# A change to a kernel

A Trainium2 kernel in raw Bass. Each change is traced through the code before it is run; then its result is given, and at the end why.

## The inputs

From the reference program:

~~~python
D_MODEL = 1024
BATCH = 1
SEQ = 512
DEPTH = 1
DEC_BATCH = 1
DEC_SEQ = 64
PAST_LEN = 512
CHUNK = 64
N_META = 16
RET_HEADS = 4
RET_DK = 64
RET_DV = 128
SWA_HEADS = 8
SWA_KV_HEADS = 2
SWA_HD = 64
WINDOW = 128
ROPE_THETA = 10000.0
N_GROUPS = 4
EXPERTS_PER_GROUP = 8
N_EXPERTS = N_GROUPS * EXPERTS_PER_GROUP
TOP_K_IN_GROUP = 2
EXPERT_FF = 256
EPS = 1e-6
NEG_INF = -1e30
RET_Q = RET_HEADS * RET_DK
RET_V = RET_HEADS * RET_DV
SWA_Q = SWA_HEADS * SWA_HD
SWA_KV = SWA_KV_HEADS * SWA_HD
MIX_WIDTH = RET_V + SWA_Q
IN_WIDTH = 2 * RET_Q + 2 * RET_V + SWA_Q + 2 * SWA_KV
SPLIT_POINTS = (RET_Q, 2 * RET_Q, 2 * RET_Q + RET_V, 2 * RET_Q + 2 * RET_V,
                2 * RET_Q + 2 * RET_V + SWA_Q, 2 * RET_Q + 2 * RET_V + SWA_Q + SWA_KV)
kernel_name = "hymba_retention_swa_hmoe_stream_step"
_drawn_inputs = setup_inputs
def setup_inputs(seed: int = 0) -> dict:
    key = jax.random.key(seed)
    ks = jax.random.split(key, 20)
    def nrm(k, shape, scale):
        return jax.random.normal(k, shape, jnp.float32) * scale
    return {
        "x_prompt": nrm(ks[0], (BATCH, SEQ, D_MODEL), 1.0),
        "x_sample": nrm(ks[1], (DEC_BATCH, DEC_SEQ, D_MODEL), 1.0),
        "cache_ret_state": nrm(ks[2], (DEPTH, DEC_BATCH, RET_HEADS, RET_DK, RET_DV), 0.1),
        "cache_swa_k": nrm(ks[3], (DEPTH, DEC_BATCH, WINDOW, SWA_KV_HEADS, SWA_HD), 1.0),
        "cache_swa_v": nrm(ks[4], (DEPTH, DEC_BATCH, WINDOW, SWA_KV_HEADS, SWA_HD), 1.0),
        "meta_tokens": nrm(ks[5], (N_META, D_MODEL), 1.0),
        "norm1_g": 1.0 + nrm(ks[6], (DEPTH, D_MODEL), 0.01),
        "w_in": nrm(ks[7], (DEPTH, D_MODEL, IN_WIDTH), D_MODEL ** -0.5),
        "q_norm_g": 1.0 + nrm(ks[8], (DEPTH, SWA_HD), 0.01),
        "k_norm_g": 1.0 + nrm(ks[9], (DEPTH, SWA_HD), 0.01),
        "ret_norm_g": 1.0 + nrm(ks[10], (DEPTH, RET_V), 0.01),
        "attn_sinks": nrm(ks[11], (DEPTH, SWA_HEADS), 0.5),
        "w_out": nrm(ks[12], (DEPTH, MIX_WIDTH, D_MODEL), MIX_WIDTH ** -0.5),
        "norm2_g": 1.0 + nrm(ks[13], (DEPTH, D_MODEL), 0.01),
        "w_group": nrm(ks[14], (DEPTH, D_MODEL, N_GROUPS), D_MODEL ** -0.5),
        "w_expert": nrm(ks[15], (DEPTH, D_MODEL, N_EXPERTS), D_MODEL ** -0.5),
        "w_gate": nrm(ks[16], (DEPTH, N_EXPERTS, D_MODEL, EXPERT_FF), D_MODEL ** -0.5),
        "w_up": nrm(ks[17], (DEPTH, N_EXPERTS, D_MODEL, EXPERT_FF), D_MODEL ** -0.5),
        "w_down": nrm(ks[18], (DEPTH, N_EXPERTS, EXPERT_FF, D_MODEL), EXPERT_FF ** -0.5),
    }
def setup_inputs(seed=0):
    import zlib
    import numpy as np
    out = dict(_drawn_inputs(seed))
    spreads = {}
    factors = {'norm1_g': 3.028,
     'q_norm_g': 8.0,
     'k_norm_g': 5.223,
     'ret_norm_g': 2.754,
     'attn_sinks': 8.0,
     'norm2_g': 3.124}
    for name, (base, spread) in spreads.items():
        noise = np.random.default_rng([zlib.crc32(name.encode()), seed]).standard_normal(out[name].shape)
        drawn = base * np.exp(spread * noise) if base else spread * noise
        out[name] = __import__('jax').numpy.asarray(drawn.astype(out[name].dtype))
    for name, factor in factors.items():
        out[name] = (out[name] * factor).astype(out[name].dtype)
    return out
~~~

## The kernel

This version passes the check below. Parts that the changes do not touch are left out, as marked.

~~~python
from contextlib import ExitStack
import numpy as np
import concourse.bass as bass
from concourse import mybir
ALU = mybir.AluOpType
ACT = mybir.ActivationFunctionType
F32 = mybir.dt.float32
F32R = mybir.dt.float32r
I32 = mybir.dt.int32
AX_X = mybir.AxisListType.X
P = 128
D = 1024
KD = D // P
SEQ, DEC, NMETA = 512, 64, 16
T_TOK = SEQ + DEC
T_ALL = T_TOK + NMETA
NT = 5
TAIL = 4
# ... lines 19 to 21 left out
QH, HD = 8, 64
# ... lines 23 to 26 left out
NG, EPG = 4, 8
NE = NG * EPG
NPAIR = NE // 2
FF = 256
CAP = 64
LEVELS = T_TOK // CAP
PER_LEVEL = 17
EPS = 1e-6
NEG = -1e30
OFF = 64.0
C_RQK, C_RV, C_RG, C_SQ, C_SKV = 0, 512, 1024, 1536, 2048
CHUNKS = [(C_SKV, 256), (C_SQ, 512), (C_RQK, 512), (C_RV, 512), (C_RG, 512)]
SKV, SQ, RQK, RV, RG = range(5)
RING = 4
OUT_K = [4, 5, 6, 7, 0, 1, 2, 3]
ORDER = [TAIL, 0, 1, 2, 3]
# ... lines 43 to 61 stand in the diff
    for n in range(len(UNITS)):
        s = u0 + n
        before[s + 1].append(("norm", n))
        before[s + 2].insert(0, ("pT", n))
        after[s + 2].append(("value", n))
        after[s].append(("score", n))
    for i, t in enumerate(ORDER):
        after[KD * RG + i].append(("rT", t))
    for par in range(2):
        after[KD * RG + NT + par].append(("meta_state", par))
    tail = [[] for _ in range(len(RUNITS) + 3)]
    for m, (t, par) in enumerate(RUNITS):
        if m > 1:
            tail[m].append(("rn", m - 2))
        if m:
            tail[m].append(("ro", m - 1))
        tail[m].append(("ra", m))
        if m > 1:
            tail[m].append(("rm", m - 2))
# ... lines 81 to 87 stand in the diff
    tail[-1].append(("states_out",))
    for t in range(NT):
        s = KD * (OUT0 + 1) + t
        after[s].append(("square", 0, t))
        after[s].append(("hT", 0, t))
        after[s + 1].append(("logit", 0, t))
    order = []
    for s in range(slots):
        if s == lone:
            for x in tail[lone - first:]:
                order += x
        order += before[s] + [("piece", s // KD, s % KD)] + after[s]
    for t in range(NT):
        order += [("evict", OUT0 + 1, t), ("square", 1, t), ("hT", 1, t)]
        if t:
            order.append(("logit", 1, t - 1))
    order.append(("logit", 1, NT - 1))
    free, held, steps = [0, 1, 2], {}, []
    last = {"kT": "kT", "qT": "qT", "rT": "rT", "meta_state": "meta_state", "score": "value", "ra": "rm",
            "hT": "logit"}
    unit = {"score": "u", "norm": "u", "pT": "u", "value": "u", "ra": "r", "ro": "r", "rn": "r", "rm": "r"}
    for x in order:
# ... lines 110 to 113 left out
        steps.append(x + (bank,))
        if kind in last.values() and key in held:
            free.append(held.pop(key))
    return steps
def rows_of(t):
    return P if t < TAIL else DEC + NMETA
def out_rows(t):
    return P if t < TAIL else DEC
def constants():
    p = np.arange(P)
    at, cols = {}, []
    def put(name, a):
# ... lines 126 to 128 left out
        cols.append(a)
# ... lines 130 to 139 left out
    half = HD // 2
# ... lines 141 to 146 left out
    step = np.stack([p, np.where(p < DEC, p, p - DEC)], 0)[..., None] + 1.0
# ... lines 148 to 153 left out
    put("token", np.where(tok < T_TOK, tok, 0))
    put("expert_row0", np.tile(np.arange(NE) * CAP, (P, 1)))
    put("pair_row0", np.tile(np.arange(NE) % 2 * CAP, (P, 1)))
    return np.ascontiguousarray(np.concatenate(cols, 1)), at
def root_steps(eng, step, x, tmp):
    u, y, a = tmp[:, 0], tmp[:, 1], tmp[:, 2]
    step(eng.tensor_scalar(y.bitcast(I32), x.bitcast(I32), -0.5, float(0x5F1FFFF9), ALU.mult, ALU.add))
    step(eng.tensor_tensor(a, y, y, ALU.mult))
    step(eng.tensor_tensor(a, a, x, ALU.mult))
    step(eng.tensor_scalar(a, a, -0.703952253, 0.703952253 * 2.38924456, ALU.mult, ALU.add))
# ... lines 164 to 166 left out
    step(eng.tensor_scalar(a, u, 0.375, -1.25, ALU.mult, ALU.add))
    step(eng.tensor_tensor(a, a, u, ALU.mult))
    step(eng.tensor_scalar(a, a, 1.875, None, ALU.add))
    step(eng.tensor_tensor(y, a, y, ALU.mult))
    return y
def stream_step(nc, consts, x_prompt, x_sample, cache_ret_state, cache_swa_k, cache_swa_v,
# ... lines 173 to 178 left out
    hn_d = nc.dram_tensor("hn_d", [T_TOK, D], F32, kind="Internal").ap()
    y_d = nc.dram_tensor("y_d", [LEVELS * NE * CAP, D], F32, kind="Internal").ap()
# ... lines 181 to 186 left out
    with ExitStack() as ctx:
        def sb(name, shape, dt=F32):
            return ctx.enter_context(nc.sbuf_tensor(name, shape, dt))
# ... lines 190 to 204 left out
        qk_g = sb("qk_g", [P, 2, HD])
        sinks = sb("sinks", [P, QH])
        w_router = sb("w_router", [P, KD, NG + NE])
        small = sb("small", [P, 160])
# ... lines 209 to 217 stand in the diff
        ssq = sb("ssq", [P, 8])
        attn = ExitStack()
        def sba(name, shape, dt=F32):
            return attn.enter_context(nc.sbuf_tensor(name, shape, dt))
        state_p = sba("state_p", [P, 2, RDV])
        state_s = sba("state_s", [P, 2, RDV])
        rope_g = sba("rope_g", [P, 2, 2, NT, HD])
        rqk = sba("rqk", [P, NT, 512])
        rv = sba("rv", [P, NT, 512])
        gate = sba("gate", [P, NT, 512])
        sk = sba("sk", [P, NT, P])
        sv = sba("sv", [P, NT, P])
        rT = sba("rT", [P, 4, T_ALL])
# ... lines 231 to 239 left out
        h_sq = squares[:, :, :].rearrange("p a n -> p (a n)")[:, 0:512]
# ... lines 241 to 246 left out
        mix_lo = sba("mix_lo", [P, 4, T_ALL], F32R)
        with nc.sbuf_tensor("sq", [P, NT, 4, 2, HD], F32) as sq:
            pass
        mix_hi = sba("mix_hi", [P, NT * 512], F32R)[:, 0:4 * T_ALL].rearrange("p (j n) -> p j n", j=4)
        xT_hi = sba("xT_hi", [P, KD, T_ALL], F32R)
        xT_lo = sba("xT_lo", [P, KD, T_ALL], F32R)
        w_raw = sba("w_raw", [P, RING, 512])
        w_hi = sba("w_hi", [P, RING, 512], F32R)
        w_lo = sba("w_lo", [P, RING, 512], F32R)
# ... lines 256 to 258 left out
        xg = rows
        y_sb = sb("y_sb", [P, 2, D])
        xgT = sb("xgT", [P, 2, KD, P])
        glu = sb("glu", [P, 3, FF])
# ... lines 263 to 271 stand in the diff
        r32 = sb("r32", [P, NT, NG, EPG])
# ... lines 273 to 279 stand in the diff
        row_k = sb("row_k", [P, 2 * NT])
        row_l = sb("row_l", [P, 2 * NT])
        lvl_a = sb("lvl_a", [P, 2 * NT])
        lvl_b = sb("lvl_b", [P, 2 * NT])
# ... lines 284 to 302 left out
        raw_in = [sem(f"raw_in{s}") for s in range(RING)]
        hi_done = sem("hi_done")
        split = sem("split")
        piece_used = sem("piece_used")
# ... lines 307 to 313 left out
        acc_free = sem("acc_free")
# ... lines 315 to 320 left out
        raw_sq = sem("raw_sq")
        raw_sq_used = sem("raw_sq_used")
        posted = sem("posted")
        k_ps = sem("k_ps")
        q_ps = sem("q_ps")
        r_ps = sem("r_ps")
        mix_clear = sem("mix_clear")
# ... lines 328 to 409 left out
        kv_out = sem("kv_out")
        STEPS = plan()
        nth = {}
        for kind in {x[0] for x in STEPS}:
            for i, x in enumerate(y for y in STEPS if y[0] == kind):
                nth[x[:-1]] = i + 1
# ... lines 416 to 421 left out
        def _(sp):
# ... lines 423 to 430 left out
            def load_piece(src, width, i, s, first):
                if not first:
                    sp.wait_ge(split, i - RING + 1)
                sp.dma_start(w_raw[:, s, 0:width], src).then_inc(raw_in[s], 16)
            for c, (col, width) in enumerate(CHUNKS):
                if c == 0:
                    for k in range(KD):
                        load_piece(w_in_v[:, k, col:col + width], width, k, k % RING, k < RING)
                    continue
                with sp.Fori(0, KD // RING) as r:
                    for s in range(RING):
                        k = r * RING + s
                        load_piece(w_in_v[:, bass.ds(k, 1), col:col + width].rearrange("p o n -> p (o n)"),
                                   width, k + KD * c, s, False)
            for n in range(2):
                for j, k in enumerate(OUT_K):
                    load_piece(w_out_v[:, k, n * 512:n * 512 + 512], 512, KD * (len(CHUNKS) + n) + j,
                               j % RING, False)
# ... lines 449 to 452 left out
            sp.wait_ge(kv_out, 16 * 6)
            sp.wait_ge(st_out, 16 * 4)
            def load_pair(p, u, first):
                if not first:
                    sp.wait_ge(gu_ps, p - 1)
                for e in range(2):
                    for m, v in enumerate((gate_v, up_v)):
                        sp.dma_start(w_moe[:, u, e, m, :], v[bass.ds(p * 2 + e, 1)].rearrange("o p n -> p (o n)")
                                     ).then_inc(gu_in[u], 16)
                if not first:
# ... lines 463 to 468 left out
            with sp.Fori(1, NPAIR // 2) as i:
# ... lines 470 to 472 left out
            n_most = sp.value_load(most_i[0:1, 0:1], min_val=0, max_val=T_TOK)
            with sp.If(n_most > CAP):
                sp.wait_ge(y_ps, NPAIR)
                with sp.Fori(1, LEVELS) as lv:
                    with sp.Fori(0, NPAIR) as p:
                        it = (lv - 1) * NPAIR + p
                        sp.wait_ge(L_y, it + 1)
                        for e in range(2):
                            for m, v in enumerate((gate_v, up_v, down_v)):
# ... lines 482 to 494 left out
        def _(pool):
            rt = w_router[:, :, :]
            def alone():
                pool.sem_inc(pool_pass, 1)
            pool.dma_start(g2_both[:, :, :], norm2_g).then_inc(g_in, 16)
            pool.dma_start(retgT[:, :], ret_norm_g).then_inc(g_in, 16)
            pool.dma_start(qk_g[:, 0, :], q_norm_g.to_broadcast([P, HD])).then_inc(g_in, 16)
# ... lines 502 to 521 stand in the diff
                steps[0] += 1
                pool.wait_ge(root_step, steps[0])
            for m, b in [x[1:] for x in STEPS if x[0] == "ro"]:
                R = out_rows(RUNITS[m][0])
# ... lines 526 to 534 stand in the diff
                    alone()
                nc.gpsimd.tensor_copy(idx_now[:, u, :], idx[:, bass.ds(p, 1)]).then_inc(idx_c, 1)
                pool.wait_ge(idx_c, p + 1)
                if not first:
                    alone()
# ... lines 540 to 547 left out
            with pool.Fori(1, NPAIR // 2) as i:
# ... lines 549 to 551 left out
            n_most = pool.value_load(most_i[0:1, 0:1], min_val=0, max_val=T_TOK)
            with pool.If(n_most > CAP):
                pool.wait_ge(xg_ps, NPAIR)
                with pool.Fori(1, LEVELS) as lv:
                    pool.wait_ge(L_idx, lv)
                    alone()
                    with pool.Fori(0, NPAIR) as p:
                        it = (lv - 1) * NPAIR + p
                        pool.wait_ge(L_xt, it + 1)
                        alone()
                        nc.gpsimd.tensor_copy(idx_now[:, 0, :], idx[:, bass.ds(p, 1)]).then_inc(L_col, 1)
                        pool.wait_ge(L_col, it + 1)
                        alone()
# ... lines 565 to 567 left out
            def fetch(levels):
                for t in range(NT):
                    for k in range(2):
                        n = out_rows(t)
                        pool.indirect_dma_start(out=y_tok[0:n, t, k, :], out_offset=None,
                                                in_=y_d[0:levels * NE * CAP, :],
# ... lines 574 to 585 left out
        def _(pe):
# ... lines 587 to 593 left out
            for t in range(NT):
                pe.wait_ge(x_in[t], 16 if t < TAIL else 32)
                R = rows_of(t)
# ... lines 597 to 608 left out
            def piece(c, kk, b):
                n = KD * c + kk
                s = n % RING
                pe.wait_ge(split, n + 1)
                width = CHUNKS[c][1] if c < OUT0 else 512
                if c < OUT0:
                    a_hi, a_lo = xT_hi[:, kk, :], xT_lo[:, kk, :]
                elif kk < 4:
                    a_hi, a_lo = mix_hi[:, kk, :], mix_lo[:, kk, :]
                    if c == OUT0:
                        pe.wait_ge(mix_clear, 1)
                        pe.wait_ge(o_hi, len(UNITS) - 3 + kk)
                        pe.wait_ge(o_lo, len(UNITS) - 3 + kk)
                else:
                    a_hi, a_lo = xT_hi[:, kk - 4, :], xT_lo[:, kk - 4, :]
                    if c == OUT0 and kk == 4:
                        pe.wait_ge(rm_hi, len(RUNITS))
                        pe.wait_ge(rm_lo, len(RUNITS))
                for t in range(NT):
                    R = rows_of(t)
                    if kk == 0 and c > 0:
                        pe.wait_ge(acc_free, nth["evict", c - 1, t])
                    for j, (a, w) in enumerate(((a_hi, w_hi), (a_hi, w_lo), (a_lo, w_hi))):
                        l = mm(acc[0:R, t, 0:width], a[:, P * t:P * t + R], w[:, s, 0:width],
                               start=(kk == 0 and j == 0), stop=(kk == KD - 1 and j == 2))
                    if kk == KD - 1:
                        l.then_inc(acc_done, 1)
                    elif t == NT - 1:
                        l.then_inc(piece_used, 1)
                if kk == KD - 1:
                    pe.wait_ge(acc_done, NT * (c + 1))
                    pe.sem_inc(piece_used, 1)
            def kT(t, b):
                R = rows_of(t)
                take(b)
                pe.wait_ge(posted, nth["post", SKV, t])
# ... lines 645 to 650 left out
            def qT(t, b):
                R = rows_of(t)
                take(b)
                pe.wait_ge(posted, nth["post", SQ, t])
# ... lines 655 to 657 left out
                l.then_inc(q_ps, 1)
                busy[b] = [(qT_ev, nth["qT", t])]
            def rT_(t, b):
                R = rows_of(t)
                take(b)
                pe.wait_ge(posted, nth["post", RQK, t])
# ... lines 664 to 668 left out
            def score(i, b):
                t, g, hh = UNITS[i]
                take(b)
                pe.wait_ge(qT_ev, nth["qT", t])
# ... lines 673 to 729 left out
            def meta_state(par, b):
                take(b)
                pe.wait_ge(acc_free, nth["evict", RV, TAIL])
                pe.wait_ge(posted, nth["post", RQK, TAIL])
                outer(DEC, NMETA, TAIL, par, b)
                busy[b] = [(st_new, st_nth["meta_state", par])]
            def ret_scores(m, b):
# ... lines 737 to 740 left out
                pe.wait_ge(rT_ev, nth["rT", t])
# ... lines 742 to 776 left out
            def hid_T(n, t, b):
                R = out_rows(t)
                take(b)
                pe.wait_ge(acc_free, nth["evict", OUT0 + n, t])
# ... lines 781 to 785 left out
            def logit(n, t, b):
                R = out_rows(t)
                pe.wait_ge(hT_ev, nth["hT", n, t])
# ... lines 789 to 793 left out
            does = {"piece": piece, "kT": kT, "qT": qT, "rT": rT_, "score": score, "pT": probs_T,
# ... lines 795 to 842 left out
            def first_half(p, u, rnd, first):
                if not first:
                    pe.wait_ge(xg_ev, p)
                rows_T(p, u, rnd * 16 + 16).then_inc(xg_ps, 1)
                pe.wait_ge(xg_ev, p + 1)
                pe.wait_ge(gu_in[u], rnd * 64 + 64)
                gate_up(u, u, u).then_inc(gu_ps, 1)
            def second_half(p, u, rnd, first):
# ... lines 851 to 853 left out
                pe.wait_ge(dn_in[u], rnd * 32 + 32)
                if not first:
# ... lines 856 to 858 left out
            pe.wait_ge(acc_free, NT * (OUT0 + 2))
# ... lines 860 to 862 left out
            with pe.Fori(1, NPAIR // 2) as i:
# ... lines 864 to 869 left out
            n_most = pe.value_load(most_i[0:1, 0:1], min_val=0, max_val=T_TOK)
            with pe.If(n_most > CAP):
                pe.wait_ge(y_ev, NPAIR)
                pe.sem_inc(L_xt, 1)
                pe.sem_inc(L_y, 1)
                with pe.Fori(1, LEVELS) as lv:
                    pe.wait_ge(L_oh, lv)
                    find_rows().then_inc(L_ips, 1)
                    with pe.Fori(0, NPAIR) as p:
# ... lines 879 to 890 left out
        def _(act):
            af = nc.scalar.activation
            steps = [0]
            def step(ins):
                ins.then_inc(act_step, 1)
                steps[0] += 1
                act.wait_ge(act_step, steps[0])
            squared = [0]
# ... lines 899 to 906 left out
            for t in range(NT):
                R = rows_of(t)
# ... lines 909 to 913 left out
                step(af(rqk[0:R, 0:2, :].rearrange("p a n -> p (a n)"), x_sb[0:R, t, :], ACT.Square,
                        accum_out=ssq[0:R, t:t + 1]))
                for half in range(2):
                    n += 1
                    act.wait_ge(xt_part, n)
                    nc.scalar.copy(xT_hi[:, 4 * half:4 * half + 4, P * t:P * t + R],
                                   part[:, half, :, 0:R]).then_inc(xt_hi, 1)
            act.wait_ge(rstd_ready, 1)
            def evict(c, t, b):
                if c >= OUT0:
                    return
                R = rows_of(t)
                r1 = rstd1[0:R, t:t + 1]
                act.wait_ge(acc_done, NT * c + t + 1)
                if c == SKV:
                    af(sk[0:R, t, :], acc[0:R, t, 0:P], ACT.Copy, scale=r1)
                    af(sv[0:R, t, :], acc[0:R, t, P:2 * P], ACT.Copy, scale=r1).then_inc(acc_free, 1)
                    return
# ... lines 932 to 952 stand in the diff
                act.dma_start(v_shift[64:128, :, :], sv[0:64, 0:4, :]).then_inc(shift_in, 16)
                act.dma_start(v_shift[0:64, 1:4, :], sv[64:128, 0:3, :]).then_inc(shift_in, 16)
                act.dma_start(own[0:64, :, 0, :], sv[0:64, 0:4, :]).then_inc(shift_in, 16)
                act.dma_start(own[0:64, :, 1, :], sv[64:128, 0:4, :]).then_inc(shift_in, 16)
            def keys_out(b):
                act.wait_ge(posted, NT)
                for out_p, out_s, rows_, old in ((k_prompt, k_sample, sk, ck), (v_prompt, v_sample, sv, cv)):
                    op = out_p.rearrange("o b w g d -> (o b w) (g d)")
                    os = out_s.rearrange("o b w g d -> (o b w) (g d)")
                    act.dma_start(op, rows_[:, 3, :]).then_inc(kv_out, 16)
                    act.dma_start(os[DEC:, :], rows_[0:DEC, TAIL, :]).then_inc(kv_out, 16)
                    act.dma_start(os[0:WINDOW - DEC, :], old[DEC:, :]).then_inc(kv_out, 16)
            def kT(t, b):
                R = rows_of(t)
                act.wait_ge(k_ps, nth["kT", t])
                if t == TAIL:
                    nc.scalar.copy(skT[:, CACHE0:CACHE0 + P], side[:, b, P:2 * P])
                nc.scalar.copy(skT[:, P * t:P * t + R], side[:, b, 0:R]).then_inc(kT_ev, 1)
            def rT_(t, b):
                R = rows_of(t)
                act.wait_ge(r_ps, nth["rT", t])
                nc.scalar.copy(rT[:, :, P * t:P * t + R],
                               side[:, b, :].rearrange("p (j n) -> p j n", j=4)[:, :, 0:R]).then_inc(rT_ev, 1)
            def score(i, b):
                R = out_rows(UNITS[i][0])
                act.wait_ge(s_max, i + 1)
                for hl in range(2):
                    af(probs[0:R, b, hl, :], side[0:R, b, 256 * hl:256 * hl + KEYS], ACT.Exp,
                       scale=HD ** -0.5, bias=soft[0:R, b, 2 + hl:3 + hl], accum_out=soft[0:R, b, 4 + hl:5 + hl])
                af(soft[0:R, b, 8:10], soft[0:R, b, 6:8], ACT.Exp).then_inc(s_exp, 1)
            def probs_T(i, b):
                R = out_rows(UNITS[i][0])
                act.wait_ge(pT_ps, i + 1)
                nc.scalar.copy(probsT[:, b, 0, :, 0:R],
                               side[:, b, 0:2 * P].rearrange("p (j n) -> p j n", j=2)[:, :, 0:R])
                nc.scalar.copy(probsT[0:CH + NMETA, b, 1, :, 0:R],
                               side[0:CH + NMETA, b, 2 * P:].rearrange("p (j n) -> p j n", j=2)[:, :, 0:R]
                               ).then_inc(pT_ev, 1)
            def value(i, b):
# ... lines 992 to 994 left out
                if i == 0:
                    act.wait_ge(mix_clear, 1)
                nc.scalar.copy(mix_hi[:, 2 * g + hh, P * t:P * t + R], side[:, b, 0:R]).then_inc(o_hi, 1)
            def ret_out(m, b):
                R = out_rows(RUNITS[m][0])
                act.wait_ge(ro_ps, m + 1)
                af(squares[0:R, b, :], side[0:R, b, 2 * P:], ACT.Square).then_inc(ro_sq, 1)
            def ret_T(m, b):
# ... lines 1003 to 1005 left out
                nc.scalar.copy(xT_hi[:, par:4:2, P * t:P * t + R], part_r[:, b, :, 0:R]).then_inc(rm_hi, 1)
# ... lines 1007 to 1012 left out
            def square(n, t, b):
                R = out_rows(t)
                act.wait_ge(acc_free, nth["evict", OUT0 + n, t])
                act.wait_ge(ssq_clear, 2)
                if nth["square", n, t] > 1:
# ... lines 1018 to 1024 stand in the diff
                if kind in does:
                    does[kind](*args)
            act.wait_ge(rstd2_rdy, 1)
            for t in range(NT):
# ... lines 1029 to 1032 left out
                af(rows[0:R, b, :], x_sb[0:R, t, :], ACT.Copy, scale=rstd2[0:R, t:t + 1]).then_inc(hn_rows, 1)
# ... lines 1034 to 1036 left out
            step(af(r4b[:, :, :], r4[:, :, :], ACT.Exp))
            act.sem_inc(r_expd, 1)
            act.wait_ge(r_exp, 2)
            af(small[:, 20:25], small[:, 25:30], ACT.Exp).then_inc(r_expd, 1)
            def pair_out(p, u, rnd, first):
                act.wait_ge(y_ps, p + 1)
                if not first:
                    act.wait_ge(y_out[u], rnd * 16)
                step_free(nc.scalar.copy(y_sb[:, u, :], acc[:, 2:4, :].rearrange("p b n -> p (b n)")), p)
# ... lines 1046 to 1050 left out
            def pair_exp(p, u, first):
                act.wait_ge(gu_ps, p + 1)
                if not first:
                    act.wait_ge(e_act, p)
                af(glu[:, 0, :], acc[:, u, 0:FF], ACT.Exp, scale=-1.0).then_inc(e_exp, 1)
# ... lines 1056 to 1061 left out
            with act.Fori(1, NPAIR // 2 - 1) as i:
# ... lines 1063 to 1068 left out
            n_most = act.value_load(most_i[0:1, 0:1], min_val=0, max_val=T_TOK)
            with act.If(n_most > CAP):
                act.wait_ge(y_out[0], 8 * NPAIR)
                act.sem_inc(L_ye, 1)
                act.sem_inc(L_out, 16)
                with act.Fori(1, LEVELS) as lv:
                    with act.Fori(0, NPAIR) as p:
                        it = (lv - 1) * NPAIR + p
                        act.wait_ge(L_gu, it + 1)
                        af(glu[:, 0, :], acc[:, 0, 0:FF], ACT.Exp, scale=-1.0).then_inc(L_ex, 1)
                        act.wait_ge(L_y, it + 2)
                        act.wait_ge(L_out, it * 16 + 16)
                        nc.scalar.copy(y_sb[:, 0, :], acc[:, 2:4, :].rearrange("p b n -> p (b n)")).then_inc(L_ye, 1)
# ... lines 1082 to 1085 left out
        def _(dve):
            tt = nc.vector.tensor_tensor
            ts = nc.vector.tensor_scalar
            stt = nc.vector.scalar_tensor_tensor
            red = nc.vector.tensor_reduce
            steps = [0]
            def step(ins):
                ins.then_inc(dve_step, 1)
                steps[0] += 1
                dve.wait_ge(dve_step, steps[0])
            def inv_root(n, R=P):
# ... lines 1097 to 1102 stand in the diff
            n = 0
            for t in range(NT):
                R = rows_of(t)
                for half in range(2):
# ... lines 1107 to 1120 left out
            step(ts(ms[:, 0:NT], ssq[:, 0:NT], 1.0 / D, EPS, ALU.mult, ALU.add))
            step(nc.vector.tensor_copy(rstd1[:, :], inv_root(NT)))
            dve.sem_inc(rstd_ready, 1)
            dve.wait_ge(g_in, 16 * 6)
            for a in range(2):
                g = qk_g[:, a:a + 1, :].to_broadcast([P, NT, HD])
                step(tt(rope_g[:, a, 0], cos_t, g, ALU.mult))
                h = HD // 2
# ... lines 1129 to 1132 left out
            def rope(src, nh, R, cos, sin):
                h = HD // 2
                s = src.rearrange("p (n d) -> p n d", n=nh)
                a = h_a[0:R, 0:nh * HD].rearrange("p (n d) -> p n d", n=nh)
                b = h_b[0:R, 0:nh * HD].rearrange("p (n d) -> p n d", n=nh)
                step(tt(a, s, cos.unsqueeze(1).to_broadcast([R, nh, HD]), ALU.mult))
                step(tt(b[:, :, 0:h], s[:, :, h:], sin[:, 0:h].unsqueeze(1).to_broadcast([R, nh, h]), ALU.mult))
                step(tt(b[:, :, h:], s[:, :, 0:h], sin[:, h:].unsqueeze(1).to_broadcast([R, nh, h]), ALU.mult))
# ... lines 1141 to 1148 stand in the diff
                    dve.wait_ge(raw_sq, squared[0])
                    step(ts(h_a[0:R, :], h_sq[0:R, :], 1.0, None, ALU.add))
                    dve.sem_inc(raw_sq_used, 1)
                    step(nc.vector.reciprocal(h_b[0:R, :], h_a[0:R, :]))
                    tt(gate[0:R, t, :], gate[0:R, t, :], h_b[0:R, :], ALU.mult).then_inc(posted, 1)
                    return
                if c == RQK:
                    raw = rqk[0:R, t, :]
                    a = rope(raw, 8, R, cos_t[0:R, t], sin_t[0:R, t])
                    tt(raw.rearrange("p (n d) -> p n d", n=8), a,
                       ret_scale[0:R, t // TAIL, :].unsqueeze(2).to_broadcast([R, 8, HD]), ALU.mult
# ... lines 1160 to 1173 stand in the diff
                    tt(raw.rearrange("p (n d) -> p n d", n=2), a, r, ALU.mult).then_inc(posted, 1)
                    return
                for g in range(2):
                    l = tt(sq[0:R, t, :, g, :], a[:, 4 * g:4 * g + 4, :],
                           factor[:, 4 * g:4 * g + 4].unsqueeze(2).to_broadcast([R, 4, HD]), ALU.mult)
                l.then_inc(posted, 1)
            def meta_v(b):
                dve.wait_ge(acc_free, NT)
# ... lines 1182 to 1184 left out
            def qT(t, b):
                R = rows_of(t)
                dve.wait_ge(q_ps, nth["qT", t])
                nc.vector.tensor_copy(sqT[:, :, P * t:P * t + R],
                                      side[:, b, :].rearrange("p (j n) -> p j n", j=4)[:, :, 0:R]
                                      ).then_inc(qT_ev, 1)
            def score(i, b):
                t, g, hh = UNITS[i]
                R = out_rows(t)
                if i == 0:
                    dve.wait_ge(q_ps, NT)
                    nc.vector.memset(mix_hi[:, :, T_TOK:].bitcast(F32), 0.0)
                    nc.vector.memset(mix_lo[:, :, T_TOK:].bitcast(F32), 0.0).then_inc(mix_clear, 1)
                dve.wait_ge(s_ps, i + 1)
                s2 = side[:, b, :].rearrange("p (h n) -> p h n", h=2)
                if t == 0:
                    nc.vector.memset(s2[0:64, :, 0:WINDOW], NEG)
                    step(nc.vector.memset(s2[64:128, :, 0:CH], NEG))
                sink = sinks[0:R, 4 * g + 2 * hh:4 * g + 2 * hh + 2]
                v = soft[0:R, b, :]
                step(red(v[:, 0:2], s2[0:R, :, 0:KEYS], AX_X, ALU.max))
                step(stt(out=v[:, 0:2], in0=v[:, 0:2], scalar=HD ** -0.5, in1=sink, op0=ALU.mult, op1=ALU.max))
                ts(v[:, 2:4], v[:, 0:2], -1.0, None, ALU.mult)
                tt(v[:, 6:8], sink, v[:, 0:2], ALU.subtract).then_inc(s_max, 1)
            def norm(i, b):
# ... lines 1210 to 1212 left out
                step(tt(v[:, 10:12], v[:, 4:6], v[:, 8:10], ALU.add))
                step(nc.vector.reciprocal(v[:, 12:14], v[:, 10:12]))
                tt(probs[0:R, b], probs[0:R, b], v[:, 12:14].unsqueeze(2).to_broadcast([R, 2, KEYS]), ALU.mult
                   ).then_inc(s_prob, 1)
            def value(i, b):
                t, g, hh = UNITS[i]
                R = out_rows(t)
                dve.wait_ge(o_hi, i + 1)
                tok = slice(P * t, P * t + R)
                tt(mix_lo[:, 2 * g + hh, tok], side[:, b, 0:R], mix_hi[:, 2 * g + hh, tok].bitcast(F32),
                   ALU.subtract).then_inc(o_lo, 1)
            def ps_state(par, b):
                return side[64 * par:64 * par + 64, b, 0:2 * P].rearrange("p (i v) -> p i v", i=2)
            def meta_state(par, b):
# ... lines 1227 to 1236 left out
            def ret_out(m, b):
# ... lines 1238 to 1244 left out
                step(tt(tmp, ps_state(par, b), state[hs], ALU.add))
                tt(state[hs], tmp, decay[hs, t // TAIL, :].unsqueeze(2).to_broadcast([64, 2, RDV]), ALU.mult
                   ).then_inc(st_new, 1)
                step(red(ssq[0:R, 0:2], squares[0:R, b, :].rearrange("p (j n) -> p j n", j=2), AX_X, ALU.add))
                ts(ms_r[0:R, b, :], ssq[0:R, 0:2], 1.0 / RDV, EPS, ALU.mult, ALU.add).then_inc(ms_ready, 1)
            def ret_norm(m, b):
                t, par = RUNITS[m]
                R = out_rows(t)
                dve.wait_ge(posted, nth["post", RG, t])
                a = h_a[0:R, 0:2 * P].rearrange("p (j n) -> p j n", j=2)
                g2 = gate[0:R, t, :].rearrange("p (j q n) -> p j q n", j=2, q=2)[:, :, par, :]
# ... lines 1256 to 1268 left out
            def evict(c, t, b):
                if c < OUT0:
                    return
                R = out_rows(t)
                cols = slice(512 * (c - OUT0), 512 * (c - OUT0) + 512)
                dve.wait_ge(acc_done, NT * c + t + 1)
                tt(x_sb[0:R, t, cols], x_sb[0:R, t, cols], acc[0:R, t, :], ALU.add).then_inc(acc_free, 1)
            def hid_T(n, t, b):
                R = out_rows(t)
                dve.wait_ge(hT_ps, nth["hT", n, t])
# ... lines 1279 to 1281 left out
            def logit(n, t, b):
                R = out_rows(t)
                if n == 0 and t == 0:
                    step(nc.vector.memset(logits[:, :, :], 0.0))
                dve.wait_ge(lg_ps, nth["logit", n, t])
                ps = side[0:R, b, 0:NG + NE]
                if n == 0:
# ... lines 1289 to 1295 stand in the diff
                if kind in does:
                    does[kind](*args)
            dve.wait_ge(sq2, 2 * NT)
            step(tt(ms[:, 0:NT], ssq2[:, 0, :], ssq2[:, 1, :], ALU.add))
            step(ts(ms[:, 0:NT], ms[:, 0:NT], 1.0 / D, EPS, ALU.mult, ALU.add))
            step(nc.vector.tensor_copy(rstd2[:, :], inv_root(NT)))
            dve.sem_inc(rstd2_rdy, 1)
            dve.wait_ge(lg_ev, 2 * NT)
            step(tt(logits[:, :, :], logits[:, :, :], rstd2[:, :].unsqueeze(2).to_broadcast([P, NT, NG + NE]),
# ... lines 1305 to 1309 left out
            def first_of(oh_out, vals, top, n):
                c = cand[:, :, 0:n]
                step(tt(c, vals, wide(top, n), ALU.is_equal))
                step(ts(small[:, 100:100 + n], iota[:, 0:n], -OFF, None, ALU.add))
                step(tt(c, c, small[:, 100:100 + n].unsqueeze(1).to_broadcast([P, NT, n]), ALU.mult))
                step(red(col(120), c, AX_X, ALU.min))
                step(tt(oh_out, c, wide(col(120), n), ALU.is_equal))
            step(red(col(30), gl, AX_X, ALU.max))
            step(tt(r4[:, :, :], gl, wide(col(30), NG), ALU.subtract))
            dve.sem_inc(r_exp, 1)
            first_of(oh_g[:, :, :], gl, col(30), NG)
            e4 = logits[:, :, NG:].rearrange("p t (g e) -> p t g e", g=NG)
            for t in range(NT):
                step(tt(r32[:, t], e4[:, t], oh_g[:, t, :].unsqueeze(2).to_broadcast([P, NG, EPG]), ALU.mult))
            step(red(el[:, :, :], r32[:, :, :, :].rearrange("p t g e -> p t e g"), AX_X, ALU.add))
            step(red(col(35), el[:, :, :], AX_X, ALU.max))
            first_of(oh_e[:, 0], el[:, :, :], col(35), EPG)
            step(stt(out=el2[:, :, :], in0=oh_e[:, 0], scalar=NEG, in1=el[:, :, :], op0=ALU.mult, op1=ALU.add))
            step(red(col(40), el2[:, :, :], AX_X, ALU.max))
            first_of(oh_e[:, 1], el2[:, :, :], col(40), EPG)
            step(tt(col(25), col(40), col(35), ALU.subtract))
            dve.sem_inc(r_exp, 1)
            for k in range(2):
                for g in range(NG):
                    step(tt(oh[:, k, :, EPG * g:EPG * g + EPG], oh_e[:, k],
                            wide(oh_g[:, :, g], EPG), ALU.mult))
            step(tt(chosen[:, :, :], oh[:, 0], oh[:, 1], ALU.add))
            step(nc.vector.memset(chosen[DEC:, TAIL, :], 0.0))
            dve.sem_inc(m_ready, 1)
            dve.wait_ge(r_expd, 2)
            step(red(col(50), r4b[:, :, :], AX_X, ALU.add))
            step(ts(col(55), col(20), 1.0, None, ALU.add))
# ... lines 1342 to 1344 left out
            for k in range(2):
                for t in range(NT):
                    o2 = oh[:, k, t, :].rearrange("p (a b) -> p a b", b=2)
                    j = k * NT + t
                    step(tt(pair_tok[:, j, :], o2[:, :, 0], o2[:, :, 1], ALU.add))
                    step(ts(pair_tok[:, j, :], pair_tok[:, j, :], const("token")[:, t:t + 1], None, ALU.mult))
            dve.wait_ge(rank_ps, 1)
            step(nc.vector.tensor_copy(rank[:, :, :], side3[:, 0:NE * NT].rearrange("p (t e) -> p t e", t=NT)))
            step(red(most[:, :], side3[:, NE * NT:NE * NT + NE], AX_X, ALU.max))
            step(nc.vector.tensor_copy(most_i[:, :], most[:, :]))
            e_row = const("expert_row0").unsqueeze(1).to_broadcast([P, NT, NE])
            p_row = const("pair_row0").unsqueeze(1).to_broadcast([P, NT, NE])
            def pick(dst, values):
                for k in range(2):
                    step(tt(tmp_k[:, k], oh[:, k], values, ALU.mult))
                step(red(dst, tmp_k[:, :, :, :].rearrange("p k t e -> p (k t) e"), AX_X, ALU.add))
            pick(rank_k[:, :], rank[:, :, :])
# ... lines 1362 to 1364 left out
            step(ts(slot_i[:, :], slot_i[:, :], CAP.bit_length() - 1, None, ALU.logical_shift_right))
            step(nc.vector.tensor_copy(lvl_a[:, :], slot_i[:, :]))
            step(tt(slot_f[:, :], slot_f[:, :], rank_k[:, :], ALU.add))
            step(stt(out=slot_f[:, :], in0=lvl_a[:, :], scalar=float((NE - 1) * CAP), in1=slot_f[:, :],
                     op0=ALU.mult, op1=ALU.add))
            step(nc.vector.tensor_copy(slot_i[:, :], slot_f[:, :]))
            step(tt(row_k[:, :], row_k[:, :], rank_k[:, :], ALU.add))
            step(nc.vector.memset(level0[:, :], 0.0))
            def rows_of_level(one):
                one(ts(lvl_a[:, :], rank_k[:, :], level0[:, 0:1], None, ALU.subtract))
                one(ts(lvl_b[:, :], lvl_a[:, :], float(CAP), 1000.0, ALU.is_ge, ALU.mult))
                one(ts(lvl_a[:, :], lvl_a[:, :], 0.0, 1000.0, ALU.is_lt, ALU.mult))
                one(tt(lvl_a[:, :], lvl_a[:, :], lvl_b[:, :], ALU.add))
                one(tt(lvl_a[:, :], lvl_a[:, :], row_k[:, :], ALU.add))
                one(ts(row_l[:, :], lvl_a[:, :], level0[:, 0:1], None, ALU.subtract))
                for j in range(2 * NT):
                    one(ts(row_oh[:, j, :], iota, row_l[:, j:j + 1], None, ALU.is_equal))
            rows_of_level(step)
            dve.sem_inc(oh_ready, 1)
            dve.wait_ge(idx_ps, 1)
            step(nc.vector.tensor_copy(idx[:, :], side3[:, 256:256 + NPAIR]))
            dve.sem_inc(slots_ready, 1)
            dve.sem_inc(idx_ready, 1)
# ... lines 1388 to 1393 left out
            def glu_steps(u, wait):
                ts(glu[:, 1, :], glu[:, 0, :], 1.0, None, ALU.add).then_inc(glu_step, 1)
# ... lines 1396 to 1426 left out
            with dve.If(n_most > CAP):
                with dve.Fori(1, LEVELS) as lv:
# ... lines 1429 to 1436 left out
                    dve.sem_inc(L_oh, 1)
# ... lines 1438 to 1450 left out
            for t in range(NT):
# ... lines 1452 to 1456 left out
                dve.sem_inc(y_fin, 1)
# ... lines 1458 to 1462 left out
def kernel(**inputs):
# ... lines 1464 to 1470 left out
    args.append(nc.dram_tensor("in_consts_dram", table.shape, _mybir.dt.float32, kind="ExternalInput").ap())
    for name in _INS:
# ... lines 1473 to 1481 left out
        args.append(nc.dram_tensor(f"in_{name}_dram", a.shape, _mybir.dt.from_np(a.dtype), kind="ExternalInput").ap())
    for i, shape in enumerate(_OUTS):
        args.append(nc.dram_tensor(f"out_{i}_dram", shape, _mybir.dt.float32, kind="ExternalOutput").ap())
# ... lines 1485 to 1487 left out
~~~

## The check

Each version is built for the chip and then run in the instruction-level simulator with its race detector on. The run must end, and the outputs must be finite and agree with the reference within bounds. A version can fail by a data race, a semaphore race, a deadlock, NaN or inf, wrong values, a read of memory that it has not written, or a refusal by the build. The simulator fills memory that was never written with NaN and refuses most reads of bytes that still belong to an earlier tile.

## Change 1, to the kernel above

~~~diff
--- before.py
+++ after.py
@@ -43,19 +43,23 @@
 UNITS = [(t, g, hh) for t in ORDER for g in range(2) for hh in range(2)]
 RUNITS = [(t, par) for t in ORDER for par in range(2)]
 OUT0 = len(CHUNKS)
+LONE = KD * OUT0 + 4
 def plan():
     slots = KD * (len(CHUNKS) + 2)
     before = [[] for _ in range(slots)]
     after = [[] for _ in range(slots)]
     for c in range(len(CHUNKS) + 1):
         after[KD * c + KD - 1] += [("evict", c, t) for t in range(NT)]
+    for c in (SKV, SQ):
+        after[KD * c + KD] += [("sums", c, t) for t in range(NT)] + [("root", c)]
     for i, t in enumerate(ORDER):
-        after[KD * SQ + i].append(("post", SKV, t))
-        after[KD * SQ + i + 1].append(("kT", t))
-        after[KD * RQK + i].append(("post", SQ, t))
-        after[KD * RQK + i + 1].append(("qT", t))
+        after[KD * SQ + i + 1].append(("post", SKV, t))
+        after[KD * RQK + i + 1].append(("post", SQ, t))
         after[KD * RV + i].append(("post", RQK, t))
         after[KD * OUT0 + i // 2].append(("post", RG, t))
+    for i, t in enumerate(ORDER):
+        after[KD * SQ + i + 3].append(("kT", t))
+        after[KD * RQK + i + 3].append(("qT", t))
     after[KD * SQ - 1].append(("meta_v",))
     after[KD * RQK - 1].append(("kv_out",))
     u0 = KD * RQK + 4
@@ -81,7 +85,7 @@
     n = len(RUNITS)
     tail[n] += [("rn", n - 2), ("ro", n - 1), ("rm", n - 2)]
     tail[n + 1] += [("rn", n - 1), ("rm", n - 1)]
-    lone = KD * OUT0 + 4
+    lone = LONE
     first = lone - 2
     for s in range(first, lone):
         after[s] += tail[s - first]
@@ -209,9 +213,10 @@
         soft = sb("soft", [P, 3, 16])
         ssq2 = sb("ssq2", [P, 2, NT])
         rstd2 = sb("rstd2", [P, NT])
-        ms = sb("ms", [P, 8])
-        xsq = sb("xsq", [P, 512])
-        root = sb("root", [P, 3, 8])
+        ms = sb("ms", [P, NT * QH])
+        root = sb("root", [P, 3, NT * QH])
+        ssq_qk = sb("ssq_qk", [P, NT * QH])
+        rstd_qk = sb("rstd_qk", [P, NT * QH])
         ms_r = sb("ms_r", [P, 3, 2])
         root_r = sb("root_r", [P, 3, 3, 2])
         rstd1 = sb("rstd1", [P, NT])
@@ -263,9 +268,11 @@
         actv = sb("actv", [P, FF])
         actT = sb("actT", [P, 2, P])
         chosen = sb("chosen", [P, NT, NE])
-        rank = sb("rank", [P, NT, NE])
+        oh_e = sb("oh_e", [P, 2, NT, EPG])
         hnT = sb("hnT", [P, 3, 4, P])
         logits = sb("logits", [P, NT, NG + NE])
+        xsq = sb("xsq", [P, 512])
+        rank = sb("rank", [P, NT, NE])
         r4 = sb("r4", [P, NT, NG])
         r4b = sb("r4b", [P, NT, NG])
         oh_g = sb("oh_g", [P, NT, NG])
@@ -273,7 +280,6 @@
         el = sb("el", [P, NT, EPG])
         el2 = sb("el2", [P, NT, EPG])
         cand = sb("cand", [P, NT, EPG])
-        oh_e = sb("oh_e", [P, 2, NT, EPG])
         oh = sb("oh", [P, 2, NT, NE])
         tmp_k = sb("tmp_k", [P, 2, NT, NE])
         rank_k = sb("rank_k", [P, 2 * NT])
@@ -502,20 +508,17 @@
             pool.dma_start(qk_g[:, 1, :], k_norm_g.to_broadcast([P, HD])).then_inc(g_in, 16)
             pool.dma_start(sinks[:, :], attn_sinks.to_broadcast([P, QH])).then_inc(g_in, 16)
             pool.dma_start(w_router[:, :, :], w_group).then_inc(g_in, 16)
-            def split_piece(i, s, rnd, width, first):
-                pool.wait_ge(raw_in[s], (rnd + 1) * 16)
-                if not first:
-                    pool.wait_ge(piece_used, i - RING + 1)
-                    alone()
-                nc.gpsimd.tensor_copy(w_hi[:, s, 0:width], w_raw[:, s, 0:width]).then_inc(hi_done, 1)
+            def split_piece(i, s, width):
                 pool.wait_ge(hi_done, i + 1)
                 nc.gpsimd.tensor_tensor(w_lo[:, s, 0:width], w_raw[:, s, 0:width],
                                         w_hi[:, s, 0:width].bitcast(F32), ALU.subtract).then_inc(split, 1)
             for k in range(KD):
-                split_piece(k, k % RING, k // RING, CHUNKS[0][1], k < RING)
-            with pool.Fori(2, 2 * OUT0 + 2) as r:
+                split_piece(k, k % RING, CHUNKS[0][1])
+            with pool.Fori(2, LONE // RING) as r:
                 for s in range(RING):
-                    split_piece(r * RING + s, s, r, 512, False)
+                    split_piece(r * RING + s, s, 512)
+            for n in range(LONE, LONE + RING - 1):
+                split_piece(n, n % RING, 512)
             steps = [0]
             def step(ins):
                 ins.then_inc(root_step, 1)
@@ -526,9 +529,10 @@
                 pool.wait_ge(ms_ready, m + 1)
                 root_steps(nc.gpsimd, step, ms_r[0:R, b, :], root_r[0:R, b])
                 pool.sem_inc(root_ready, 1)
-            with pool.Fori(2 * OUT0 + 2, 2 * (OUT0 + 2)) as r:
+            split_piece(LONE + RING - 1, RING - 1, 512)
+            with pool.Fori(LONE // RING + 1, 2 * (OUT0 + 2)) as r:
                 for s in range(RING):
-                    split_piece(r * RING + s, s, r, 512, False)
+                    split_piece(r * RING + s, s, 512)
             def gather(p, u, first):
                 if not first:
                     pool.wait_ge(xg_ps, p - 1)
@@ -932,21 +936,35 @@
                 dst = {SQ: sq[0:R, t].rearrange("p h g d -> p (h g d)"), RQK: rqk[0:R, t, :],
                        RV: rv[0:R, t, :], RG: gate[0:R, t, :]}[c]
                 af(dst, acc[0:R, t, :], ACT.Copy, scale=r1).then_inc(acc_free, 1)
-            def post(c, t, b):
+            def squares_of(c, t, b):
                 R = rows_of(t)
                 act.wait_ge(acc_free, nth["evict", c, t])
-                if c == RQK:
-                    return
                 if squared[0]:
                     act.wait_ge(raw_sq_used, squared[0])
                 squared[0] += 1
-                if c == RG:
-                    af(h_sq[0:R, :], gate[0:R, t, :], ACT.Exp, scale=-1.0).then_inc(raw_sq, 1)
-                elif c == SKV:
+                if c == SKV:
                     af(h_sq[0:R, 0:P], sk[0:R, t, :], ACT.Square).then_inc(raw_sq, 1)
                 else:
                     af(h_sq[0:R, :], sq[0:R, t].rearrange("p h g d -> p (h g d)"), ACT.Square
                        ).then_inc(raw_sq, 1)
+            def post(c, t, b):
+                if c != RG:
+                    return
+                R = rows_of(t)
+                act.wait_ge(acc_free, nth["evict", c, t])
+                act.wait_ge(raw_sq_used, squared[0])
+                squared[0] += 1
+                af(h_sq[0:R, :], gate[0:R, t, :], ACT.Exp, scale=-1.0).then_inc(raw_sq, 1)
+            def high(n):
+                if n >= KD * (OUT0 + 2):
+                    return
+                s, width = n % RING, CHUNKS[0][1] if n < KD else 512
+                act.wait_ge(raw_in[s], 16 * (n // RING + 1))
+                if n >= RING:
+                    act.wait_ge(piece_used, n - RING + 1)
+                nc.scalar.copy(w_hi[:, s, 0:width], w_raw[:, s, 0:width]).then_inc(hi_done, 1)
+            def piece(c, kk, b):
+                high(KD * c + kk + RING - 1)
             def meta_v(b):
                 act.wait_ge(acc_free, NT)
                 own = v_own[:, :, :].rearrange("p (t c) d -> p t c d", c=2)
@@ -1018,7 +1036,10 @@
                     act.wait_ge(sq2, nth["square", n, t] - 1)
                 af(xsq[0:R, :], x_sb[0:R, t, 512 * n:512 * n + 512], ACT.Square,
                    accum_out=ssq2[0:R, n, t:t + 1]).then_inc(sq2, 1)
-            does = {"evict": evict, "post": post, "meta_v": meta_v, "kv_out": keys_out, "kT": kT, "rT": rT_,
+            for n in range(RING - 1):
+                high(n)
+            does = {"piece": piece, "evict": evict, "sums": squares_of, "post": post, "meta_v": meta_v,
+                    "kv_out": keys_out, "kT": kT, "rT": rT_,
                     "score": score, "pT": probs_T, "value": value, "ro": ret_out, "rm": ret_T,
                     "states_out": states_out, "square": square}
             for kind, *args in STEPS:
@@ -1097,6 +1118,7 @@
                 return root_steps(nc.vector, step, ms[0:R, 0:n], root[0:R, :, 0:n])
             step(nc.vector.memset(ssq[:, :], 1.0))
             dve.sem_inc(ssq_clear, 1)
+            step(nc.vector.memset(ssq_qk[:, :], 1.0))
             step(nc.vector.memset(ssq2[:, :, :], 1.0))
             dve.sem_inc(ssq_clear, 1)
             dve.wait_ge(c_in, 32)
@@ -1141,8 +1163,23 @@
                 step(tt(a, a, b, ALU.add))
                 return a
             squared = [0]
+            def sums(c, t, b):
+                R, nh = rows_of(t), 2 if c == SKV else QH
+                squared[0] += 1
+                dve.wait_ge(raw_sq, squared[0])
+                step(red(ssq_qk[0:R, nh * t:nh * t + nh],
+                         h_sq[0:R, 0:nh * HD].rearrange("p (n d) -> p n d", n=nh), AX_X, ALU.add))
+                dve.sem_inc(raw_sq_used, 1)
+            def factors(c, b):
+                n = NT * (2 if c == SKV else QH)
+                step(ts(ms[:, 0:n], ssq_qk[:, 0:n], 1.0 / HD, EPS, ALU.mult, ALU.add))
+                step(nc.vector.tensor_copy(rstd_qk[:, 0:n], inv_root(n)))
+            posts = [0]
             def post(c, t, b):
                 R = rows_of(t)
+                if posts[0]:
+                    dve.wait_ge(posted, posts[0])
+                posts[0] += 1
                 dve.wait_ge(acc_free, nth["evict", c, t])
                 if c == RG:
                     squared[0] += 1
@@ -1160,14 +1197,8 @@
                        ).then_inc(posted, 1)
                     return
                 nh, kind = (2, 1) if c == SKV else (QH, 0)
-                w = nh * HD
-                squared[0] += 1
-                dve.wait_ge(raw_sq, squared[0])
-                step(red(ssq[0:R, 0:nh], h_sq[0:R, 0:w].rearrange("p (n d) -> p n d", n=nh), AX_X, ALU.add))
-                dve.sem_inc(raw_sq_used, 1)
-                step(ts(ms[0:R, 0:nh], ssq[0:R, 0:nh], 1.0 / HD, EPS, ALU.mult, ALU.add))
+                factor = rstd_qk[0:R, nh * t:nh * t + nh]
                 raw = sk[0:R, t, :] if c == SKV else sq[0:R, t].rearrange("p h g d -> p (h g d)")
-                factor = inv_root(nh, R)
                 a = rope(raw, nh, R, rope_g[0:R, kind, 0, t], rope_g[0:R, kind, 1, t])
                 if c == SKV:
                     r = factor.unsqueeze(2).to_broadcast([R, nh, HD])
@@ -1289,7 +1320,7 @@
                     nc.vector.tensor_copy(logits[0:R, t, :], ps).then_inc(lg_ev, 1)
                 else:
                     tt(logits[0:R, t, :], logits[0:R, t, :], ps, ALU.add).then_inc(lg_ev, 1)
-            does = {"evict": evict, "post": post, "meta_v": meta_v, "qT": qT, "score": score, "norm": norm,
+            does = {"evict": evict, "sums": sums, "root": factors, "post": post, "meta_v": meta_v, "qT": qT, "score": score, "norm": norm,
                     "value": value, "meta_state": meta_state, "ra": ret_scores, "ro": ret_out,
                     "rn": ret_norm, "rm": ret_T, "hT": hid_T, "logit": logit}
             for kind, *args in STEPS:
~~~

### Trace

1. The diff, hunk by hunk.
 - `plan()`: adds `LONE = 44`, and adds "sums" x5 and "root" after slots 8 and 16. "post" moves to slots 9..13 and 17..21; "kT" moves to 11..15 and "qT" to 19..23.
 - Buffers: `ms` and `root` grow to 40 columns; `ssq_qk` and `rstd_qk` are new; `xsq`, `rank` and `oh_e` are reordered.
 - Pool: `split_piece` loses the w_hi copy and its waits on `raw_in` and `piece_used`. Its loop is divided around the root steps.
 - Act: gains `squares_of`, `high` and `piece`; `post` is kept for RG only.
 - DVE: gains `sums`, `factors` and a `posted` wait, and `post` reads `rstd_qk`.

2. Piece counts. KD*(OUT0+2) = 56 pieces. Pool does 0..7, then r=2..10 (LONE//RING = 11) gives 8..43, then 44, 45, 46, then the root steps, then 47, then r=12..13 gives 48..55. All 56 appear once, in order, with slot n % 4. Piece 47 uses s=3, and 47%4=3. The wait `hi_done >= i+1` in Fori uses i = r*4+s.

3. Act's `high`. The prologue does n=0,1,2, and the steps then do n = KD*c+kk+3, which is 3..58 with 56 and up returning. Widths: n<8 gives 256, otherwise 512. The `raw_in[s]` wait is 16*(n//4+1), which matches one load per slot per round. The `piece_used` wait is n-3: n=4 waits for 1 (piece 0), so w_hi slot 0 is free. Piece 55 gets its high at slot 52.

4. Can w_lo be overwritten while PE reads it? Pool's write of w_lo for piece i waits on `hi_done >= i+1`; that increment came from an act copy that waited for `piece_used >= i-3`. The order is transitive. Overwriting w_raw: sp waits `split >= i-3`, the pool subtract, which follows the w_hi copy, so both readers are done. `hi_done` is incremented only by act. Act's copies finish in order, and the ScalarE queue is strict FIFO as the Trainium skill states.

5. Does act deadlock? At step ("piece", slot n), act waits `piece_used >= n`, meaning piece n-1 finished (n+3-4+1 = n). PE finishes piece n-1 only if it passed the steps before it, and act has already done the act work before this step. The act step at slot n therefore needs PE through slot n-1's piece, then act's `after` items. PE's `after[n-1]` items lie between pieces, and act's items of that slot precede `piece n` in order. At a chunk end, piece 7 increments `piece_used` after `acc_done` with no evict needed. PE piece n-1 with kk=0 needs evict of c-1, whose act items come at after[8c-1], before the act step of slot 8c+1.

6. PE piece 40 (c=OUT0, kk=0) uses OUT_K order: kk=0..3 read mix_hi on weights 4..7, waiting on `mix_clear` and `o_hi` up to 17..20. kk=4 is slot 44 and waits `rm_hi >= 10`. The lone tail runs before slot 44. Pool needs piece 44's split before slot 44, and 45, 46 before the root steps. Act's high for 44, 45, 46 happens at slots 41, 42, 43, and 47 at slot 44.
 - Pool waits `hi_done >= 47` for piece 46, so the act step at slot 43 must be reached; it waits `piece_used >= 43`, PE finishing piece 42.
 - The first retention items sit at after[42] and after[43]. tail[0] holds only "ra"; tail[1] holds "ro" 0 and "ra" 1. Any item needing `root_ready` ("rn") first appears in tail[2], which is placed at slot 44 before its piece.
 - So the act step at slot 43 precedes the "rn" items. It stands behind after[42], which holds the fifth RG post and tail[0], and nothing there needs roots. Pool gets to root m=0 after 46, which needs only that act step. Closed.
 - Pool's split of 47 follows all ten roots, and act's high(47) at slot 44 follows the tail. PE needs piece 47 at slot 47 only.

7. `raw_in` for 44..46: sp loads i=46 after `split >= 43`, fine. During the roots, sp holds piece 51's load until split 48, the split of piece 47; no cycle.

8. "sums" order and `squared`. Act's squares: for SKV, t=0..4 in slot 8, each waiting `raw_sq_used >= squared`. DVE sums wait `raw_sq`. They alternate one by one. Is h_sq (an alias of squares) shared? `h_sq` is 512 columns; "ro" uses squares later, as in the old order. Act has only 10 squares before RG, and previously also SKV 5, SQ 5, RG 5, so RG's `raw_sq_used >= 10` is the same. DVE's RG post: `squared[0] += 1` gives 11, matching.

9. "sums" is put at after[8], after evict of chunk 0 at after[7]; for SQ at after[16]. Act waits `acc_free >= nth["evict", SKV, t]`, reading sk which act itself evicted; the wait is on completion. DVE sums read h_sq only. SQ evict writes sq at after[15], and sums reads it at after[16]. DVE `post` SQ still waits `acc_free`.

10. ssq_qk. Memset 1.0 over 40 columns, 128 rows. sums for SKV write columns 2t..2t+1 (0..9), rows R. TAIL has 80 rows; rows 80..127 stay 1.0. For SQ columns 8t..8t+7. Rows 80+ in the tail columns stay 1.0, finite. `factors` uses n=10 then 40 on all 128 rows: ms[:,0:40], root[:, :, 0:40]. inv_root(n) defaults R=P. Every op is stepped. `inv_root` for 5 columns at norm1 and norm2 still fits 40. Is rstd_qk overwritten by the SQ root while SKV posts still read it? SKV posts are at slots 9..13, the root at 16, on the same DVE; the final SKV post's last `tt` is not stepped but increments `posted`.
 - The SKV post reads factor `r` in its last op, unstepped. The first SQ write of rstd_qk comes after sums, whose wait is on `raw_sq` from act. Does act wait for `posted`? Act's `keys_out` at after[15] waits `posted >= NT`, so act passes 5 posts before squares of SQ at slot 16. The chain raw_sq 6 orders it.

11. The `posted` wait in `post`: `posts[0]` counts DVE posts; every post increments `posted` once: RG, RQK, SKV, SQ. But RV? plan posts only RQK and RG, SKV, SQ. Last SQ ops have two tts, with only `l` incrementing; h_a was read by the first as well. VectorE queue is strict FIFO, so completion of the second follows. Order of posts vs `nth` index: SKV 1..5, SQ 6..10, RQK 11..15, RG 16..20. PE waits match the count.

12. kT at slot 11+i, post at 9+i: PE take(b) banks. kT runs through 15 and the sums at 16. `u0 = KD*RQK+4 = 20`; score n at after[20+n], needing qT of unit's t. qT i at after[19+i] was slots 17+i before. Unit n has t = ORDER[n//4], so n=0..3 need ORDER[0] (qT at slot 19), n=4 at slot 24 needs qT i=1 (slot 20). qT of i=4 at 23. The qT loop was appended after the post loop, while "score" comes later, so order within slot is post, qT, score. Score i==0 on DVE waits `q_ps >= NT` (5).
 - Trips: score 0 is at after[20]. Only qT 0 (slot 19) and qT 1 (slot 20) precede it on PE; qT 2..4 come at slots 21..23. Before the change qT i was at after[17+i], so qT 4 was at slot 21, also after score 0 at slot 20.
 - So the old DVE also waited at slot 20 for `q_ps` 5, needing PE's qT at slot 21. PE's qT 4 needed `posted` for SQ i=4 at slot 20: the old post 4 was at after[20], before score 0 in slot order. So old DVE could complete it, and PE could proceed to slot 21.
 - Now SQ posts are at after[17+i]: i=4 is at slot 21, after score 0. `after[KD * RQK + i + 1].append(("post", SQ, t))` with i=4 gives 16+4+1 = 21. DVE at score 0 (slot 20) waits `q_ps >= 5`; the fifth qT on PE waits `posted >= nth["post", SQ, t]` = 10 for ORDER[4], which DVE issues at slot 21, after score 0.

13. Check of step 12's constants. RQK is index 2, KD=8, so KD*RQK = 16; `u0 = KD * RQK + 4` = 20; score n=0 sits in `after[s]`, s = u0 = 20. `CHUNKS` order SKV=0, SQ=1, RQK=2 agrees. The DVE runs STEPS in program order: `for kind, *args in STEPS`. The wait is `if i == 0: dve.wait_ge(q_ps, NT)`, and `q_ps` is incremented only by PE's qT (`l.then_inc(q_ps, 1)`), once per t as printed. Only the four earlier posts (slots 17..20) have issued.
 - Could the fifth increment come otherwise? PE's `qT(TAIL)` has omitted lines, but the closing `l.then_inc(q_ps, 1)` is printed once per qT; five qTs make NT. Nothing else is shown incrementing it.
 - DVE waits on `q_ps` 5; PE is at the fifth qT (slot 23), or sooner blocked on score's `s_max`, with `posted` at 9. A cycle on every schedule.

14. Remaining places. The moves of `xsq`, `rank` and `oh_e` in the layout depend on omitted aliasing lines between attention-scope and later buffers; the printed lines do not decide those. `w_raw` on Act, a copy to F32R, is legal for ScalarE.

15. Forecast. The weight ring, the lone slot and the batched roots hold as traced. The fault met first, on every schedule, is DVE waiting in the first score for five query transposes while its own fifth SQ post stands one slot later. The run is expected to stop in slots 20 to 23 with DVE and PE waiting on each other.

Verdict before the run: it deadlocks (chance of passing: 4 in 100).

### Result

The version deadlocked.

~~~text
DeadlockException: Deadlock detected!
simulate(): machine quiescent with 55 timeline(s) still parked — deadlock:
  core 0 I-1427: parked on SemWait { wait: SyncWait { sync_type: semaphore, id: 146, ant_name: Some("s_prob"), wait_mode: sem_ge_imm, wait_value: Some(1), wait_reg: None }, receive_overhead_ns: 29 }
  core 0 I-1445: parked on DeviceAcq
~~~

## Trying a fix

Step 12 found it: DVE's `score` 0 in slot 20 waits `q_ps >= 5`, but its fifth SQ post stands in slot 21 and PE's fifth `qT` in slot 23. PE is likely the `s_prob >= 1` waiter, at `pT` 0 before piece 22. So posts must end by slot 20, and `qT` by slot 21.

~~~diff
--- before.py
+++ after.py
@@ -55,10 +55,10 @@
     for i, t in enumerate(ORDER):
         after[KD * SQ + i + 1].append(("post", SKV, t))
-        after[KD * RQK + i + 1].append(("post", SQ, t))
+        after[KD * RQK + i].append(("post", SQ, t))
         after[KD * RV + i].append(("post", RQK, t))
         after[KD * OUT0 + i // 2].append(("post", RG, t))
     for i, t in enumerate(ORDER):
         after[KD * SQ + i + 3].append(("kT", t))
-        after[KD * RQK + i + 3].append(("qT", t))
+        after[KD * RQK + i + 1].append(("qT", t))
     after[KD * SQ - 1].append(("meta_v",))
     after[KD * RQK - 1].append(("kv_out",))
~~~

SQ posts now fill slots 16 to 20, the first behind `sums` and `root` in slot 16, so `rstd_qk` is ready. The transposes fill 17 to 21; the fifth precedes `pT` 0 on PE, and Act has split the high parts through piece 23 by slot 20. `mix_clear` keeps its guard, and post numbers stay unchanged. Remaining risks are later faults that the deadlock hid: the moved `xsq`, `rank` and `oh_e`, or the ring around the lone slot. Chance of passing: 80 in 100.

The patched version passed the check.

The run confirms that the deadlock is gone and that the weight ring, batched roots and moved buffers pass the simulator; the patched version was not run on a chip. It cures the fault and keeps the batching. Given up are the later SQ post and `qT` slots, and the slot between the SQ root and its first post. Placing `qT` at `i + 2` with `u0` one later is another place, untested. The `pT` wait was a guess at left-out lines, marked likely.

## Why change 1 failed

Before the change `qT` lay in slots 17 to 21, all ahead of `pT` 0, and the last SQ post came before score 0 within one slot; that order protected the full-count wait.

The rule comes from the code: PE, Act and DVE each run `STEPS` in one order, and a wait must not stand ahead of work on which its own increments depend, through whatever engine. A chip would hang too.

The trace in hindsight. Step 12 decided it. Step 13 is false in "PE is at the fifth qT (slot 23), or sooner blocked on score's `s_max`": by the schedule and the parked `s_prob` wait, PE stops at `pT` 0, at the head of slot 22, with three transposes behind it and the fourth and fifth still ahead. The late fifth post that step 15 names is a real second obstacle, but PE never reaches the transpose that waits for it. The patched version has neither obstacle. Steps 2 to 7 on the weight ring, and step 10, agree with the pass, which showed no fault there in the simulator. Step 14 rested on left-out aliasing lines.

To carry over. When steps of a shared schedule are moved to later slots, list every wait whose counted increments come from them or depend on them, here `q_ps` at NT, and check on each engine that nothing those increments need stands behind that wait or behind a step that depends on what follows it.
